# A change to a kernel

A Trainium2 kernel in raw Bass. Each change is traced through the code before it is run; then its result is given, and at the end why.

## The inputs

From the reference program:

~~~python
D_MODEL = 1024
BATCH = 1
SEQ = 256
DEPTH = 2
CHUNK = 64
Q_BLOCK = 128
RMS_EPS = 1e-6
D_FF = 2816
POOL_WINDOWS = (2, 4, 8, 16)
POOL_GROUP = D_MODEL // 8
POOL_WIDTH = POOL_GROUP * len(POOL_WINDOWS)
FOX_HEADS = 8
FOX_HEAD_DIM = D_MODEL // (2 * FOX_HEADS)
FOX_WIDTH = FOX_HEADS * FOX_HEAD_DIM
AB_IN = POOL_WIDTH + 3 * FOX_WIDTH + FOX_HEADS
AB_MIX = POOL_WIDTH + FOX_WIDTH
MLA_HEADS = 16
MLA_NOPE = 64
MLA_ROPE = 32
MLA_V = 64
MLA_Q_LORA = 256
MLA_KV_LORA = 128
MLA_IN = MLA_Q_LORA + MLA_KV_LORA + MLA_ROPE
ROPE_THETA = 10000.0
N_EVEN = (DEPTH + 1) // 2
N_ODD = DEPTH // 2
N_A_LAYERS = DEPTH // 2
N_B_LAYERS = DEPTH - N_A_LAYERS
EPS = 1e-6
NEG = -1e30
M_HEADS = 8
M_DV = D_MODEL // M_HEADS
M_DQK = M_DV // 2
M_CHUNK = 64
N_QH = 16
N_KVH = 4
HEAD_DIM = 64
CMP_BLOCK = 32
CMP_STRIDE = 16
CMP_HIDDEN = 256
SEL_BLOCK = 64
SEL_TOPK = 16
WINDOW = 512
Q_BLOCK_2 = 64
FORCE_SCORE = 1e4
_drawn_inputs = setup_inputs
def setup_inputs(seed=0):
    out = dict(first_inputs(seed))
    for name, value in second_inputs(seed + 1).items():
        if name != "x":
            out[name + "_2"] = value
    return out
def setup_inputs(seed=0):
    import zlib
    import numpy as np
    out = dict(_drawn_inputs(seed))
    spreads = {}
    factors = {'mla_q_norm': 6.131,
     'mla_kv_norm': 4.02,
     'ffn_norm_2': 3.245,
     'a_g_head_2': 5.45,
     'kv_norm_2': 8.0,
     'cmp_pe_2': 8.0,
     'k_norm_2': 8.0,
     'b_q_norm_2': 8.0}
    for name, (base, spread) in spreads.items():
        noise = np.random.default_rng([zlib.crc32(name.encode()), seed]).standard_normal(out[name].shape)
        drawn = base * np.exp(spread * noise) if base else spread * noise
        out[name] = __import__('jax').numpy.asarray(drawn.astype(out[name].dtype))
    for name, factor in factors.items():
        out[name] = (out[name] * factor).astype(out[name].dtype)
    return out
~~~

## The kernel

This version passes the check below. Parts that the changes do not touch are left out, as marked.

~~~python
from contextlib import ExitStack
import numpy as np
import concourse.bass as bass
from concourse import mybir
F32 = mybir.dt.float32
F32R = mybir.dt.float32r
I32 = mybir.dt.int32
ALU = mybir.AluOpType
ACT = mybir.ActivationFunctionType
AX = mybir.AxisListType
P = 128
S = 256
NT = S // P
D = 1024
KC = D // P
F = 2816
EPS = 1e-6
# ... lines 18 to 24 left out
NQ, NKV, HD = 16, 4, 64
CMP_BLOCK, CMP_STRIDE, CMP_HID = 32, 16, 256
# ... lines 27 to 30 left out
ARENA = 8224
# ... lines 32 to 36 left out
_at = 0
for _name, _n in (("ident", P), ("pick", 8), ("tri", S),
                  ("cmp_mask", 2 * CP), ("cmp_row_ok", 2), ("inv_count", 4 * PADT), ("inv_freq", ROPE // 2),
                  ("neg_half", 16), ("halves", 2)):
# ... lines 41 to 47 left out
        at, n = CONST[name]
# ... lines 49 to 53 left out
    for at, g in MASKS.values():
# ... lines 55 to 69 left out
GAIN_ROWS = {}
_at = 0
for _name, _n in (("norm_ffn", 32), ("norm_mix", 16), ("ffn_norm_2", 32), ("mix_norm_2", 16), ("kv_norm_2", 8),
                  ("mla_q_norm", 2), ("mla_kv_norm", 1), ("pool_scale", 4), ("a_g_head_2", 8), ("k_norm_2", 3),
                  ("b_q_norm_2", 1)):
    GAIN_ROWS[_name] = (_at, _n)
# ... lines 76 to 78 left out
KINDS = (0, 1, 2)
def unit(src, cut, half):
    return dict(src=src, cut=cut, half=half)
def mixer_units(W):
    def cols(w, c0):
        return unit(w[:, c0:c0 + 256].rearrange("(c p) n -> p c n", p=P), "cols", (KC, P))
    def rows(w, k0, nk, c0, n):
# ... lines 86 to 91 left out
    fox = [[cols(ab, 0), cols(ab, 256), cols(ab, 512)], [cols(ab, 768), cols(ab, 1024), cols(ab, 1280)],
           [rows(ab, 0, 4, 1536, 512), rows(ab, 4, 4, 1536, 512), o(abo, 0)], [o(abo, 1), o(abo, 2), o(abo, 3)]]
    mi, qb, kvb, mo = W["mla_w_in"], W["mla_w_q_b"], W["mla_w_kv_b"], W["mla_w_out"]
    last_q = unit(qb[:, 1024:1536].rearrange("(c p) n -> p c n", p=P), "one", (2, 512))
    mla = [[rows(mi, 0, 4, 0, MLA_IN), rows(mi, 4, 4, 0, MLA_IN), wide(qb, 0, 1024)],
           [last_q, wide(kvb, 0, 2048), o(mo, 0)], [o(mo, 1), o(mo, 2), o(mo, 3)]]
# ... lines 98 to 105 left out
    kv = [[g(0, 0), g(0, 1), g(1, 0)], [g(1, 1), g(2, 0), g(2, 1)], [c1(0, 0), c1(0, 1), c1(1, 0)],
          [c1(1, 1), None, None]]
    b, bo = W["b_w_in_2"], W["b_w_out_2"]
    q = lambda i: rows(b, 2 * i, 2, 0, D)
    nsa = [[q(0), q(1), q(2)], [q(3), o(bo, 0), o(bo, 1)], [None, o(bo, 2), o(bo, 3)]]
    return dict(fox=fox, mla=mla, mlstm=mls, kv=kv, nsa=nsa)
PHASES = ("ffn0", "fox", "ffn1", "ffn2", "mla", "ffn3", "ffn4", "mlstm", "ffn5", "kv", "ffn6", "nsa", "ffn7")
DOWN_BASE = 2
NSA_GROUP = 6
UNITS = {"fox": 3 * FOX_H // 4, "mla": 3 * MLA_H // 4, "nsa": NKV * NSA_GROUP}
BASE = {"fox": 0, "mla": UNITS["fox"], "nsa": UNITS["fox"] + UNITS["mla"]}
class Stream:
    def __init__(self, units):
# ... lines 119 to 126 left out
        self.count, self.slot_last, self.landing, self.raw_last, self.done = {}, {}, {}, {}, {}
# ... lines 128 to 139 left out
        for u in KINDS:
            n, last, raw, raw_before = 0, {}, [0, 0], [0, 0]
# ... lines 142 to 149 stand in the diff
                        continue
                    n += 1
# ... lines 152 to 155 left out
                    else:
                        self.slot_last[tile, u] = last.get(t)
                        last[t] = self.done[tile, u]
                if x is not None:
                    raw_before[b % 2] = n
# ... lines 161 to 188 stand in the diff
    units = mixer_units(W)
    stream = Stream(units)
    n_of, slot_last, landing, raw_last, done_at = (stream.count, stream.slot_last, stream.landing, stream.raw_last,
                                                   stream.done)
    ctx = ExitStack()
    with ctx:
        def sb(name, shape, dt=F32):
            return ctx.enter_context(nc.sbuf_tensor(name, shape, dt))
        def sem(name):
            return ctx.enter_context(nc.semaphore(name))
        raw = sb("raw", [P, 2, 3, 2048])
        wh = sb("wh", [P, 2, 3, 1024], F32R)
        wl = sb("wl", [P, 2, 3, 1024], F32R)
        h = sb("h", [P, NT, D])
        y = sb("y", [P, NT, D])
        xh = sb("xh", [P, KC, S], F32R)
        xl = sb("xl", [P, KC, S], F32R)
        mh = sb("mh", [P, KC, S], F32R)
        ml = sb("ml", [P, KC, S], F32R)
# ... lines 208 to 214 stand in the diff
        arena = sb("arena", [P, ARENA])
        small_h = sb("small_h", [P, NSMALL], F32R)
        small_l = sb("small_l", [P, NSMALL], F32R)
        w2 = sb("w2", [P, 2, 2, HD])
        st = sb("st", [P, 208])
        A = [ctx.enter_context(nc.psum_tensor(f"A{i}", [P, 512], F32)) for i in range(4)]
        G = [ctx.enter_context(nc.psum_tensor(f"G{i}", [P, 512], F32)) for i in range(2)]
        X = [ctx.enter_context(nc.psum_tensor(f"X{i}", [P, 512], F32)) for i in range(2)]
# ... lines 223 to 225 left out
        def cut(buf, at, *shape):
            n = int(np.prod(shape))
            flat = buf[:, at:at + n]
            if len(shape) == 1:
                return flat
            names = "abcd"[:len(shape)]
            return flat.rearrange(f"p ({' '.join(names)}) -> p {' '.join(names)}", **dict(zip(names, shape)))
# ... lines 233 to 235 left out
        ident, tri = cst("ident"), cst("tri")
# ... lines 237 to 250 left out
        sumsq, meansq, rstd, rstd2 = stat(2), stat(2), stat(2), stat(2)
# ... lines 252 to 258 left out
        x_landed = [sem(f"x_landed{t}") for t in range(NT)]
        masks_landed = sem("masks_landed")
        const_landed, rows_landed, small_landed, w2_landed = (sem("const_landed"), sem("rows_landed"),
                                                              sem("small_landed"), sem("w2_landed"))
        gfin_landed = sem("gfin_landed")
        gain0_landed, gain0_turned = sem("gain0_landed"), sem("gain0_turned")
        rows_turned, gain_ready = sem("rows_turned"), sem("gain_ready")
        small_hi, small_ready = sem("small_hi"), sem("small_ready")
        raw_landed = [[sem(f"raw{p}{u}_landed") for u in KINDS] for p in (0, 1)]
        hi_done = [sem(f"hi{u}_done") for u in KINDS]
        lo_done = [sem(f"lo{u}_done") for u in KINDS]
        used = [sem(f"used{u}") for u in KINDS]
        h_ready, sq_done, ms_ready, rstd_ready = sem("h_ready"), sem("sq_done"), sem("ms_ready"), sem("rstd_ready")
        turned = sem("turned")
        xhi_done, xlo_done, acc_done = sem("xhi_done"), sem("xlo_done"), sem("acc_done")
        sig_ready, gated_done, hid_done = sem("sig_ready"), sem("gated_done"), sem("hid_done")
        hid_turned, hidh_done, hidl_done = sem("hid_turned"), sem("hidh_done"), sem("hidl_done")
        stored = sem("stored")
        tlin_out, small_done, row_out = sem("tlin_out"), sem("small_done"), sem("row_out")
        small_sum, small_out = sem("small_sum"), sem("small_out")
        dve_chain, act_chain, pool_chain = sem("dve_chain"), sem("act_chain"), sem("pool_chain")
        st_ready, e_done, w_done, pv_done, o_out = (sem("st_ready"), sem("e_done"), sem("w_done"), sem("pv_done"),
                                                    sem("o_out"))
        o_turned, o_hi, o_lo, qk_turned, qk_out_a, qk_out_v = (sem("o_turned"), sem("o_hi"), sem("o_lo"), sem("qk_turned"),
                                                               sem("qk_out_a"), sem("qk_out_v"))
        mx_ready, mx_pow = sem("mx_ready"), sem("mx_pow")
        unit_s, unit_m, unit_e, unit_t = sem("unit_s"), sem("unit_m"), sem("unit_e"), sem("unit_t")
        unit_et, unit_pv, unit_n = sem("unit_et"), sem("unit_pv"), sem("unit_n")
        ev = {}
        def event(name):
            if name not in ev:
                ev[name] = sem(name)
            return ev[name]
        T0 = stream.first
        UP = PADT + S
        rows_in, masks_in, small_in = cut(arena, 3264, S), cut(arena, 3264 + S, 6 * P), cut(arena, 4288, NSMALL)
# ... lines 295 to 299 left out
        fox = dict(u=cut(arena, 0, 4, UP), s1=cut(arena, 1088, 4, UP), s2=cut(arena, 2176, 4, UP),
                   q=[x[:].rearrange("p (a c) s -> p a (c s)", a=2)[:, :, 0:2 * S] for x in (xh, xl)], q_in=cut(arena, 3264, 4, S), k_in=cut(arena, 4288, 4, S),
                   k=([x[:].rearrange("p a (b s) -> p (a b) s", b=2) for x in (hidh, hidl)],
                      [mh[:, 4:KC, :], ml[:, 4:KC, :]]),
                   v=cut(arena, 5312, NT, FOX_H, HD + 1),
                   pw=cut(arena, 6352, 4, P), diff=cut(arena, 6864, 4, S), o=cut(yf, 1024, NT, FOX_H * HD),
                   z=cut(yf, 0, 16), e=cut(yf, 16, 16), logf=cut(yf, 32, 16), nz=cut(yf, 64, 16),
                   fix=cut(yf, 512, 64), bf=stat(FOX_H))
        mla = dict(q=cut(arena, 0, NT, MLA_H * QK), k=cut(arena, 3072, NT, MLA_H * QK),
                   v=cut(arena, 6144, NT, MLA_H, MLA_V + 1),
                   cin=cut(yf, 0, NT, MLA_IN), cn=cut(yf, 832, NT, Q_LORA + KV_LORA),
                   o=cut(arena, 0, NT, MLA_H * QK)[:, :, 0:MLA_H * MLA_V], eps=stat(NT), rq=stat(NT),
                   cos=cut(st, pair_at, NT, 16), sin=cut(st, pair_at + 32, NT, 16), ss=stat(NT, 2), ms=stat(NT, 2), rs=stat(NT, 2),
                   rs_in=cut(yf, 1600, NT, 16), rc_in=cut(yf, 1632, NT, 16), ang=cut(yf, 1664, NT, 16),
                   turn=cut(yf, 1696, NT, 16), kr=cut(yf, 1760, NT, ROPE),
                   t1=cut(work, 0, 16, 16), t2=cut(work, 256, 16, 16), pos=stat(2), posi=stat(2))
        mls = dict(q=cut(arena, 0, 4, S), k=cut(arena, 1024, 4, S), v=cut(arena, 2048, NT, ML_H, ML_DV + 1),
                   og=cut(arena, 4112, KC, S), o=cut(arena, 6160, NT, ML_H, ML_DV + 1),
                   z=cut(yf, 0, NT, 16), F=cut(yf, 32, NT, 8), e=cut(yf, 48, NT, 8), logf=cut(yf, 64, NT, 8),
                   nz=cut(yf, 80, NT, 8), R=cut(yf, 96, NT, 8), den=cut(yf, 112, NT, 8),
# ... lines 320 to 325 stand in the diff
                   kvc=cut(arena, 3712, NT, 8, P), cT=cut(arena, 5760, 8, S),
                   hkr=cut(work, 0, 2, CMP_HID), hk=cut(work, 512, 2, 2, 60), kcn=cut(work, 2100, P),
                   blk=cut(work, 0, 16, 60), ksw=cut(work, 1024, NT, 8, HD),
                   qd=cut(arena, 0, 16, 2, HD), q=cut(arena, 3712, NT, D), g=cut(arena, 5760, NT, 48),
                   sq=cut(arena, 6112, NT, 4, HD), sq0=cut(arena, 6624, NT, 4, HD), pc=cut(arena, 5856, NT, 4, CP),
                   cPT=cut(arena, 3216, NT, P), tmp=cut(work, 2048, 4, HD), o=y[:],
                   ss=cut(st, pair_at, 32), ms=cut(st, pair_at + 32, 32), rs=stat(32))
# ... lines 333 to 335 left out
        def raw_view(block, u):
            spec = stream.blocks[block][u]
            if spec == "ffn":
                shape = (2, D) if u == 2 else (KC, 256)
            else:
                shape = tuple(spec["src"].shape[1:])
            return raw[:, block % 2, u, 0:shape[0] * shape[1]].rearrange("p (c n) -> p c n", c=shape[0])
# ... lines 343 to 360 left out
        def prepare_hi(tile, u, turn=None):
            if tile >= stream.tiles or not stream.real(tile, u):
# ... lines 363 to 369 stand in the diff
            nc.scalar.activation(hi, r, ACT.Copy).then_inc(hi_done[u], 1)
# ... lines 371 to 430 left out
        def wait_half(eng, name, tile, u):
            by, n = done_at[T0[name] + tile, u]
            eng.wait_ge(used[by], n)
# ... lines 434 to 456 left out
        def _(sp):
            x_tiles = W["x"].rearrange("b (t p) n -> (b t) p n", p=P)
            for t in range(NT):
                sp.dma_start(h[:, t, :], x_tiles[t]).then_inc(x_landed[t], 16)
            def load(block_no, u, src, turn=None):
                at = 0 if turn is None else turn
                if raw_last[block_no, u]:
                    sp.wait_ge(lo_done[u], raw_last[block_no, u] + 4 * at)
# ... lines 465 to 471 stand in the diff
                sp.dma_start(masks_in, W["const"][:, NCONST:]).then_inc(masks_landed, 16)
                at = 0
                for name in list(GAIN_ROWS)[1:]:
                    first, n = GAIN_ROWS[name]
                    if name in ("k_norm_2", "b_q_norm_2"):
                        for d in (0, HD):
                            sp.dma_start(rows_in[first:first + n, d:d + HD], W[name]).then_inc(rows_landed, 16)
                            at += 16
                    else:
                        src = W[name]
                        if len(src.shape) == 1:
                            src = src.rearrange("(r p) -> r p", p=P)
                        elif src.shape[1] != P:
                            src = src.rearrange("a (r p) -> (a r) p", p=P)
                        sp.dma_start(rows_in[first:first + n, 0:P], src).then_inc(rows_landed, 16)
# ... lines 487 to 493 stand in the diff
                if name.startswith("ffn"):
                    f = int(name[3:])
                    if f < 4:
                        gate, up, down = (W[k][f // 2, f % 2] for k in ("ffn_w_gate", "ffn_w_up", "ffn_w_down"))
                    else:
                        w_in = W["ffn_w_in_2"][(f - 4) // 2, f % 2]
                        gate, up, down = w_in[:, 0:F], w_in[:, F:2 * F], W["ffn_w_out_2"][(f - 4) // 2, f % 2]
# ... lines 501 to 513 left out
            for t in range(NT):
                sp.wait_ge(h_ready, READY["out"][t])
                sp.dma_start(out_tiles[t], h[:, t, :]).then_inc(stored, 16)
            sp.wait_ge(stored, 16 * NT)
        @block.gpsimd
        def _(pool):
            def row(dram, n):
                return dram.rearrange("(a n) -> a n", a=1).to_broadcast([P, n])
            def small_loads():
# ... lines 523 to 527 left out
                pool.dma_start(fox["bf"], row(W["ab_b_forget"], FOX_H)).then_inc(small_landed, 16)
                pool.dma_start(mls["bif"], row(W["a_b_if_2"], 2 * ML_H)).then_inc(small_landed, 16)
                pool.dma_start(fox["pw"], W["pool_w"].rearrange("g p n -> p g n")).then_inc(small_landed, 16)
                pool.dma_start(w2[:], W["cmp_w2_2"].rearrange("k (c p) n -> p k c n", p=P)).then_inc(w2_landed, 16)
                pool.dma_start(mla["posi"].bitcast(I32), W["positions"].rearrange("b (t p) -> p (b t)", p=P), allow_slow_non_contiguous=True
                               ).then_inc(w2_landed, 16)
            def power(o, a, n, wait, count, done):
                pool.wait_ge(wait, count)
                nc.gpsimd.tensor_tensor(o, a, cst("neg_half")[0:a.shape[0], 0:n], ALU.pow).then_inc(done, 1)
            def squares(kvg):
                part = nsa["q"].rearrange("p t (h n) -> p t h n", n=HD)[:, :, 4 * kvg:4 * kvg + 4, :]
                nc.gpsimd.tensor_tensor(nsa["sq"], part, part, ALU.mult).then_inc(event("nsa_sq"), 1)
            chain = [0]
            def link(ins):
                chain[0] += 1
                ins.then_inc(pool_chain, 1)
                pool.wait_ge(pool_chain, chain[0])
            def trailing_means():
# ... lines 546 to 555 left out
                for g, w in enumerate(POOL_W):
# ... lines 557 to 559 left out
                link(last)
                link(G_.tensor_copy(df[:, :, 0:PADT], fix.rearrange("p (g n) -> p g n", g=4)))
# ... lines 562 to 570 stand in the diff
                    small_loads()
                if name == "fox":
                    trailing_means()
                if name == "mla":
                    power(mla["rs"].rearrange("p a b -> p (a b)"), mla["ms"].rearrange("p a b -> p (a b)"), 4, mx_ready, 1, mx_pow)
                if name == "mlstm":
                    for f in range(2):
                        part = slice(4 * f, 4 * f + 4)
                        pool.wait_ge(event("ml_ms"), f + 1)
                        nc.gpsimd.tensor_tensor(mls["d"][:, :, part], mls["a"][:, :, part],
# ... lines 581 to 588 stand in the diff
                    for kvg in range(NKV):
                        own = slice(8 * kvg, 8 * kvg + 8)
# ... lines 591 to 600 stand in the diff
                        for t in range(NT):
                            src = q[:, t, 4 * kvg:4 * kvg + 4, :].unsqueeze(2).to_broadcast([P, 4, 2, HD])
                            by = rs[:, 4 * t:4 * t + 4].unsqueeze(2).unsqueeze(3).to_broadcast([P, 4, 2, HD])
                            at = 8 * (kvg % 2) + 4 * t
                            nc.gpsimd.tensor_tensor(nsa["qd"][:, at:at + 4, :, :], src, by, ALU.mult
# ... lines 606 to 609 left out
        def _(pe):
# ... lines 611 to 614 left out
            def turn_stream(name, half):
# ... lines 616 to 618 left out
                else:
                    pe.wait_ge(h_ready, HALF_READY[name][half])
                for b in (2 * half, 2 * half + 1):
                    for i in range(2):
                        c = 2 * b + i
                        for t in range(NT):
                            last = nc.tensor.transpose(NB[b][:, i * S + t * P:i * S + (t + 1) * P],
                                                       h[:, t, c * P:(c + 1) * P], ident)
                    last.then_inc(turned, 1)
            def wait_chunk(name, i):
                pe.wait_ge(xlo_done, KC * TRANSPOSED[name] + i + 1)
# ... lines 630 to 636 stand in the diff
                    at = 0 if turn is None else 4 * turn
                    tile = base + 2 * b + half
                    for u in (0, 1):
                        pe.wait_ge(lo_done[u], n_of[tile, u] + at)
                    for i, c in enumerate(CHUNKS[4 * half:4 * half + 4]):
# ... lines 642 to 670 left out
                def wait_down(b, turn=None):
                    at = 0 if turn is None else 4 * turn
                    pe.wait_ge(lo_done[2], n_of[base + 2 * b + 1, 2] + at)
# ... lines 674 to 749 left out
            def rows(name, entry, banks, seen, total, firsts=False):
# ... lines 751 to 890 left out
            def fox_mixer():
                pe.wait_ge(gain_ready, 3)
# ... lines 893 to 953 left out
                    t = T0["mla"] + tile
# ... lines 955 to 1081 left out
                        t = T0["kv"] + tile
# ... lines 1083 to 1114 left out
            def compress_last():
# ... lines 1116 to 1123 left out
                nc.tensor.transpose(X[0][:, 448:508], nsa["kcn"][0:60, :], ident[0:60, 0:60]).then_inc(event("kv_kc"), 1)
# ... lines 1125 to 1226 left out
        def _(act):
            A_ = nc.scalar.activation
            chain = [0]
            def link(ins):
                chain[0] += 1
                ins.then_inc(act_chain, 1)
                act.wait_ge(act_chain, chain[0])
            act.dma_start(const[:], W["const"][:, 0:NCONST]).then_inc(const_landed, 16)
            first, n = GAIN_ROWS["norm_ffn"]
            act.dma_start(rows_in[first:first + n, 0:P], W["norm_ffn"].rearrange("a (r p) -> (a r) p", p=P)
                          ).then_inc(gain0_landed, 16)
# ... lines 1238 to 1247 stand in the diff
                act.wait_ge(turned, 4 * k + c // 2 + 1)
                if c % 2:
                    act.wait_ge(xlo_done, KC * k + CHUNKS.index(c - 1) + 1)
                A_(xh[:, c, :], NB[c // 2][:, c % 2 * S:(c % 2 + 1) * S], ACT.Copy,
                   scale=gcol(g, g0 + c)).then_inc(xhi_done, 1)
            def norm_stream(name):
                for i in range(4):
                    chunk_hi(name, i)
# ... lines 1256 to 1261 stand in the diff
                        act.wait_ge(h_ready, READY[name][t])
                    A_(y[:, t, :], h[:, t, :], ACT.Square, accum_out=sumsq[:, t:t + 1]).then_inc(sq_done, 1)
            def ffn(name):
                f, base = int(name[3:]), T0[name]
                def sigmoid(b, turn=None):
                    at = 0 if turn is None else 4 * turn
                    by, n = done_at[base + 2 * b + 1, 1]
                    act.wait_ge(used[by], n + at)
                    for t in range(NT):
                        A_(sig[:, t, :], GB[b % 2][t][:, 0:S], ACT.Sigmoid, scale=rstd[:, t:t + 1]).then_inc(sig_ready, 1)
# ... lines 1272 to 1276 left out
                def step(b, turn=None):
                    for u in (0, 1):
                        prepare_hi(base + 2 * b, u, turn)
                    sigmoid(b - 1, turn)
                    for u in (0, 1):
                        prepare_hi(base + 2 * b + 1, u, turn)
                    for half in (0, 1):
# ... lines 1284 to 1295 stand in the diff
                step(1)
# ... lines 1297 to 1307 left out
            def start(name):
# ... lines 1309 to 1311 left out
                act.wait_ge(rstd_ready, NT * NORM[name] + 2)
# ... lines 1313 to 1318 left out
            def exponents(name, n):
# ... lines 1320 to 1324 left out
                for l in range(4 // (t + 1)):
                    by = unscaled(heads[l // 2], t) if name == "nsa" and n < NSA_GROUP else 1.0
# ... lines 1327 to 1329 left out
            def turned_out(name, n):
# ... lines 1331 to 1333 left out
                A_(probs_t[:, n % 2, :], X[n % 2][:, :], ACT.Copy).then_inc(unit_et, 1)
# ... lines 1335 to 1341 left out
            A_(gain[:, 0:FIRST_GAINS], X[0][:, 0:FIRST_GAINS], ACT.Copy).then_inc(gain_ready, 1)
            act.wait_ge(gain_ready, 1)
            def small_weights():
                act.wait_ge(rows_turned, 1)
# ... lines 1346 to 1348 left out
                for i, name in enumerate(MASKS):
# ... lines 1350 to 1353 left out
                    else:
                        A_(dst[:, 2 * P:4 * P], src[:, P:], ACT.Copy)
# ... lines 1356 to 1362 stand in the diff
            def fox_mixer():
# ... lines 1364 to 1372 left out
                    prep("fox", tile + 2)
# ... lines 1374 to 1412 left out
            def mla_mixer():
# ... lines 1414 to 1419 left out
                for t in range(NT):
                    last = A_(mla["cin"][:, t, at:MLA_IN], G[t][:, at:MLA_IN], ACT.Copy, scale=rstd[:, t:t + 1])
# ... lines 1422 to 1426 left out
                act.wait_ge(event("mla_cin"), 2)
# ... lines 1428 to 1434 stand in the diff
                prep("mla", 3, (1,))
# ... lines 1436 to 1499 left out
                    prep("mlstm", tile + 2)
# ... lines 1501 to 1589 left out
            def with_compress():
                def gate(kind):
                    wait_half(act, "kv", *((5, 1), (7, 0))[kind])
                    A_(nsa["hkr"][0:60, kind, :], X[kind][0:60, 0:CMP_HID], ACT.Sigmoid).then_inc(event("kv_sig"), 1)
# ... lines 1594 to 1636 left out
            def nsa_mixer():
# ... lines 1638 to 1690 left out
                prep("nsa", 5, (2,))
                prep("nsa", 6, (0, 1))
# ... lines 1693 to 1700 stand in the diff
                        small_weights()
# ... lines 1702 to 1704 left out
        def _(dve):
            V = nc.vector
            chain = [0]
            def link(ins):
                chain[0] += 1
                ins.then_inc(dve_chain, 1)
                dve.wait_ge(dve_chain, chain[0])
# ... lines 1712 to 1716 left out
            def residual_bank(name, scale, q):
# ... lines 1718 to 1723 left out
                V.scalar_tensor_tensor(col, A[RES[q]][:, :], scale, col, ALU.mult, ALU.add).then_inc(h_ready, 1)
            def residual(name, scale):
# ... lines 1726 to 1741 stand in the diff
                dve.wait_ge(xhi_done, KC * k + i + 1)
                V.scalar_tensor_tensor(xl[:, c, :], NB[c // 2][:, c % 2 * S:(c % 2 + 1) * S], gcol(g, g0 + c),
                                       xh[:, c, :].bitcast(F32), ALU.mult, ALU.subtract).then_inc(xlo_done, 1)
            def norm_stream(name):
                n = NORM[name]
                before = BEFORE.get(name)
                for i in range(4):
# ... lines 1749 to 1763 stand in the diff
                                           small_h[:, c0:c0 + KC * n].bitcast(F32), ALU.subtract)
                last.then_inc(small_ready, 1)
            def ffn(name):
                f, base = int(name[3:]), T0[name]
# ... lines 1768 to 1784 left out
                def step(b, turn=None):
                    for u in (0, 1):
                        prepare_lo(base + 2 * b, u, turn)
                    hidden(b - 1, turn)
                    for u in (0, 1):
                        prepare_lo(base + 2 * b + 1, u, turn)
                    for half in (0, 1):
# ... lines 1792 to 1800 stand in the diff
                prep(name, 0, (2,))
                prep(name, 1, (2,))
# ... lines 1803 to 1808 stand in the diff
                        step(b, m)
# ... lines 1810 to 1813 left out
                if name in AFTER:
# ... lines 1815 to 1821 left out
            def maxima(name, n):
# ... lines 1823 to 1826 left out
                last = V.tensor_reduce(top, G[n % 2][:, :].rearrange("p (l s) -> p l s", l=count), AX.X, ALU.max, negate=True)
# ... lines 1828 to 1834 stand in the diff
                        by = nsa["rs"][:, heads[0]:heads[0] + 2].unsqueeze(2).to_broadcast([P, 2, 2])
                        pair = top.rearrange("p (h b) -> p h b", b=2)
                        last = V.tensor_tensor(pair, pair, by, ALU.mult)
# ... lines 1838 to 1854 left out
            def start(name):
                norm_stream(name)
                prep(name, 0, (2,))
                dve.wait_ge(rstd_ready, NT * NORM[name] + 2)
# ... lines 1859 to 1884 left out
                    for e in TLIN["fox"][3 * tile:3 * tile + 3]:
# ... lines 1886 to 1888 left out
                    prep("fox", tile + 2)
# ... lines 1890 to 1929 left out
            def mla_mixer():
# ... lines 1931 to 1933 left out
                for c in range(3):
                    g = gcol("mla_q_norm", c) if c < 2 else gcol("mla_kv_norm", 0)
                    dve.wait_ge(event("mla_c_hi"), c + 1)
# ... lines 1937 to 1943 stand in the diff
                last.then_inc(mx_ready, 1)
# ... lines 1945 to 1962 left out
                dve.wait_ge(mx_pow, 1)
                V.tensor_scalar(mla["rq"], mla["rs"][:, :, 0], QK ** -0.5, None, ALU.mult).then_inc(event("mla_rq"), 1)
# ... lines 1965 to 2016 left out
            def mlstm_mixer():
# ... lines 2018 to 2076 left out
                    prep("mlstm", tile + 2)
# ... lines 2078 to 2083 left out
                def measure(f):
# ... lines 2085 to 2092 left out
                    V.tensor_scalar(a_[:, :, part], a_[:, :, part], 1.0 / ML_DV, EPS, ALU.mult, ALU.add).then_inc(event("ml_ms"), 1)
# ... lines 2094 to 2116 left out
                for i in range(ML_H):
                    dve.wait_ge(e_done, i + 1)
                    V.tensor_tensor(PT[:, i % 2, :], PT[:, i % 2, :], X[i % 2][:, 0:TRI], ALU.mult).then_inc(w_done, 1)
# ... lines 2120 to 2140 left out
            def kv_stage():
# ... lines 2142 to 2154 left out
                ss = nsa["ss"][:, 0:16].rearrange("p (t g) -> p t g", t=NT)
# ... lines 2156 to 2187 left out
                V.tensor_scalar(nsa["ms"][:, 0:16], nsa["ss"][:, 0:16], 1.0 / HD, EPS, ALU.mult, ALU.add
                                ).then_inc(mx_ready, 1)
            def with_compress():
                def gate(kind):
                    dve.wait_ge(event("kv_sig"), kind + 1)
                    x = nsa["hkr"][0:60, kind, :]
# ... lines 2194 to 2200 stand in the diff
                    V.tensor_tensor(dup[:, :, d, :], k, wide(nsa["rs"][:, 0:16].unsqueeze(2), 16, HD), ALU.mult
                                    ).then_inc(event("kv_dup"), 1)
                prep("kv", 7)
                gate(0)
                prep("ffn6", 0, (1,))
                for i in range(4):
                    chunk_lo("ffn6", i)
                prep("ffn6", 1, (1,))
                prep("ffn6", 0, (0,))
                gate(1)
                dve.wait_ge(event("kv_k2sq"), 1)
                V.tensor_scalar(nsa["ms"][0:60, 16:17], nsa["ss"][0:60, 16:17], 1.0 / HD, EPS, ALU.mult, ALU.add
                                ).then_inc(mx_ready, 1)
# ... lines 2214 to 2220 stand in the diff
                last.then_inc(event("kv_kcn"), 1)
                for i in range(6, KC):
                    chunk_lo("ffn6", i)
                means(NORM["ffn6"])
            def nsa_mixer():
# ... lines 2226 to 2238 left out
                ss, ms, rs = nsa["ss"][:, 16:24], nsa["ms"][:, 16:24], nsa["ms"][:, 24:32]
                def query_sums(kvg):
# ... lines 2241 to 2244 left out
                    link(V.tensor_reduce(nsa["ss"][:, ring], sq.rearrange("p t h n -> p (t h) n"), AX.X, ALU.add))
                    V.tensor_scalar(nsa["ms"][:, ring], nsa["ss"][:, ring], 1.0 / HD, EPS, ALU.mult, ALU.add).then_inc(mx_ready, 1)
# ... lines 2247 to 2255 left out
                def compressed_scores(kvg):
# ... lines 2257 to 2261 left out
                        link(V.tensor_tensor(pc, src, wide(nsa["rs"][:, 0:8].rearrange("p (t h) -> p t h", t=NT).unsqueeze(3),
                                                           NT, 4, CP), ALU.mult))
# ... lines 2264 to 2266 left out
                    V.tensor_tensor(pcr, pcr, wide(ss.unsqueeze(2), 8, CP), ALU.subtract).then_inc(event("nsa_pl"), 1)
                def compressed_probs(kvg):
# ... lines 2269 to 2273 left out
                    V.tensor_tensor(pcr, pcr, wide(rs.unsqueeze(2), 8, CP), ALU.mult).then_inc(event("nsa_pc"), 1)
# ... lines 2275 to 2328 left out
                last = V.memset(fox[x][:, :, 0:PADT], 0.0)
# ... lines 2330 to 2337 stand in the diff
                    mixers[name]()
TURNED_BEFORE = {"fox": 0, "mla": 2, "nsa": 6}
def o_count(name, c):
    base = {"fox": 0, "mla": 8, "mlstm": 16, "nsa": 24}[name]
    if name == "mlstm" or name == "fox" and c < 4:
        return base + c + 1
    if name == "fox":
# ... lines 2345 to 2351 stand in the diff
    import concourse.bacc as bacc
    from concourse.bass_utils import run_bass_kernel_spmd
    nc = bacc.Bacc("TRN2", target_bir_lowering=False, num_devices=1)
    arrays, W = {}, {}
# ... lines 2356 to 2360 left out
        W[name] = given(name, a)
# ... lines 2362 to 2365 left out
        W[name] = W[name][0]
# ... lines 2367 to 2374 left out
~~~

## The check

Each version is built for the chip and then run in the instruction-level simulator with its race detector on. The run must end, and the outputs must be finite and agree with the reference within bounds. A version can fail by a data race, a semaphore race, a deadlock, NaN or inf, wrong values, a read of memory that it has not written, or a refusal by the build. The simulator fills memory that was never written with NaN and refuses most reads of bytes that still belong to an earlier tile.

## Change 1, to the kernel above

~~~diff
--- before.py
+++ after.py
@@ -142,8 +142,10 @@
             for b, block in enumerate(self.blocks):
                 x = block[u]
                 if x is not None:
-                    raw[b % 2] += 1
-                    self.landing[b, u] = 16 * raw[b % 2]
+                    for t in (0, 1):
+                        if t == 0 or b == 0 and u < 2:
+                            raw[b % 2] += 1
+                        self.landing[2 * b + t, u] = 16 * raw[b % 2]
                     self.raw_last[b, u] = raw_before[b % 2]
                 for t in (0, 1):
                     if x is None or (t == 1 and x != "ffn" and x["cut"] == "one"):
@@ -161,28 +163,23 @@
     def real(self, tile, u):
         return (tile, u) in self.count
 CHUNKS = (0, 2, 1, 3, 4, 6, 5, 7)
-NORMS = ("ffn0", "fox", "ffn1", "ffn2", "mla", "ffn3", "final", "ffn4", "mlstm", "ffn5", "kv", "ffn6", "nsa", "ffn7")
+NORMS = ("ffn0", "fox", "ffn1", "ffn2", "mla", "ffn3", "ffn4", "mlstm", "ffn5", "kv", "ffn6", "nsa", "ffn7")
 NORM = {name: n for n, name in enumerate(NORMS)}
-TRANSPOSED = {name: n for n, name in enumerate(x for x in NORMS if x != "final")}
+TRANSPOSED = {name: n for n, name in enumerate(NORMS)}
 RESIDUAL = {name: n for n, name in enumerate(x for x in PHASES if x != "kv")}
 READY, HALF_READY = {}, {}
 _at = 0
 for _name in NORMS:
     READY[_name] = (_at - 1, _at) if _at else (0, 0)
     HALF_READY[_name] = (_at - 2, _at) if _at else (0, 0)
-    if _name == "final":
-        _at += 2
-        READY["after_final"] = (_at - 1, _at)
-    elif _name != "kv":
+    if _name != "kv":
         _at += 4
-READY["ffn4"] = READY["after_final"]
-HALF_READY["ffn4"] = (READY["ffn4"][1],) * 2
 READY["out"] = (_at - 1, _at)
 RES = (0, 2, 1, 3)
 BEFORE = dict(zip(PHASES[1:], PHASES))
 AFTER = dict(zip(PHASES, PHASES[1:]))
 def joined(name):
-    return AFTER.get(name) if name not in ("ffn3", "kv") else None
+    return AFTER.get(name) if name != "kv" else None
 SMALL = {"fox_f": (0, FOX_H), "ml_if": (64, 2 * ML_H), "nsa_g": (192, 3 * NQ)}
 NSMALL = 192 + 8 * 48
 def blocks_program(nc, W, out):
@@ -208,7 +205,7 @@
         const = sb("const", [P, NCONST])
         const_r = sb("const_r", [P, P + 8 + 10 * P], F32R)
         gain = sb("gain", [P, NGAIN])
-        pe_col = sb("pe_col", [P, 2 * CMP_BLOCK // 2])
+        pe_col = sb("pe_col", [P, CMP_BLOCK + KC])
         work = sb("work", [P, 2304])
         hidh = sb("hidh", [P, 2, 2 * S], F32R)
         hidl = sb("hidl", [P, 2, 2 * S], F32R)
@@ -320,6 +317,8 @@
                    ssq=cut(yf, 128, NT, 8), a=cut(yf, 144, NT, 8), b=cut(yf, 160, NT, 8), c=cut(yf, 176, NT, 8),
                    d=cut(yf, 192, NT, 8), m=cut(yf, 208, NT, 8), top=cut(yf, 512, 2, P + S), li=cut(yf, 1280, S),
                    bif=stat(2 * ML_H), junk=cut(work, 1792, P), sc=cut(yf, 512, 4, S))
+        final = dict(by=cut(arena, 0, D), y=cut(arena, D, NT, D), ss=mla["ss"][:, 0, :], ms=mla["ms"][:, 0, :],
+                     rs=mla["rs"][:, 0, :], eps=mla["eps"])
         nsa = dict(kS=cut(arena, 0, NKV, S), kW=cut(arena, 1024, NKV, S), kC=cut(arena, 2048, NKV, CP),
                    vS=cut(arena, 2176, NT, NKV, HD + 1), vW=cut(arena, 2696, NT, NKV, HD + 1),
                    vC=cut(arena, 7168, NKV, 4, HD),
@@ -363,7 +362,7 @@
                 return
             r, hi, _ = half_views(tile, u)
             at = 0 if turn is None else turn
-            nc.scalar.wait_ge(raw_landed[tile // 2 % 2][u], landing[tile // 2, u] + 16 * at)
+            nc.scalar.wait_ge(raw_landed[tile // 2 % 2][u], landing[tile, u] + 16 * at)
             if slot_last[tile, u]:
                 by, n = slot_last[tile, u]
                 nc.scalar.wait_ge(used[by], n + 4 * at)
@@ -465,7 +464,13 @@
                 sp.dma_start(raw_view(block_no, u), src).then_inc(raw_landed[block_no % 2][u], 16)
             def ffn_block(gate, up, down, base, b, turn=None):
                 c0 = 256 * b if turn is None else 512 * turn + 256 * b
-                for u, w in ((0, gate), (1, up)):
+                if base + b == 0:
+                    for t in (0, 1):
+                        rows = slice(t * KC // 2, (t + 1) * KC // 2)
+                        for u, w in ((0, gate), (1, up)):
+                            sp.dma_start(raw_view(0, u)[:, rows, :], w.rearrange("(c p) n -> p c n", p=P)[:, rows, 0:256]
+                                         ).then_inc(raw_landed[0][u], 16)
+                for u, w in ((0, gate), (1, up)) if base + b else ():
                     load(base + b, u, w.rearrange("(c p) n -> p c n", p=P)[:, :, bass.ds(c0, 256)], turn)
                 load(base + b, 2, down[bass.ds(c0, 256), :].rearrange("(t p) n -> p t n", p=P), turn)
             def late_loads():
@@ -487,7 +492,9 @@
                         at += 16
                 sp.dma_start(rows_in[0:32, P:2 * P], W["cmp_pe_2"].rearrange("k (j e) d -> (k j) (e d)", e=2)
                                ).then_inc(rows_landed, 16)
-                at += 16
+                sp.dma_start(rows_in[32:32 + KC, P:2 * P], W["norm_final"].rearrange("(r p) -> r p", p=P)
+                             ).then_inc(rows_landed, 16)
+                at += 32
                 assert at == ROWS_COUNT
             for name in PHASES:
                 base = T0[name] // 2
@@ -562,9 +569,11 @@
                 G_.tensor_tensor(df, df, u[:, :, body], ALU.subtract).then_inc(event("fox_diff"), 1)
             pool.wait_ge(const_landed, 16)
             for n, name in enumerate(NORMS):
-                if name == "final":
+                if name == "ffn3":
                     pool.wait_ge(h_ready, READY["ffn3"][1])
-                    pool.dma_start(arena[:, 0:D], row(W["norm_final"], D)).then_inc(gfin_landed, 16)
+                    pool.dma_start(final["by"], row(W["norm_final"], D)).then_inc(gfin_landed, 16)
+                if name == "ffn4":
+                    power(final["rs"], final["ms"], NT, mx_ready, 2, mx_pow)
                 for t in range(NT):
                     power(rstd[:, t:t + 1], meansq[:, t:t + 1], 1, ms_ready, NT * n + t + 1, rstd_ready)
                 if n == 0:
@@ -581,8 +590,8 @@
                                                 cst("neg_half")[:, 0:8].rearrange("p (t n) -> p t n", t=NT), ALU.pow
                                                 ).then_inc(event("ml_pow"), 1)
                 if name == "kv":
-                    power(nsa["rs"][:, 0:16], nsa["ms"][:, 0:16], 16, mx_ready, 2, mx_pow)
-                    power(nsa["rs"][0:60, 16:17], nsa["ms"][0:60, 16:17], 1, mx_ready, 3, mx_pow)
+                    power(nsa["rs"][:, 0:16], nsa["ms"][:, 0:16], 16, mx_ready, 3, mx_pow)
+                    power(nsa["rs"][0:60, 16:17], nsa["ms"][0:60, 16:17], 1, mx_ready, 4, mx_pow)
                 if name == "nsa":
                     q = nsa["q"].rearrange("p t (h n) -> p t h n", n=HD)
                     pool.wait_ge(row_out, ROW_OUT["nsa"])
@@ -591,10 +600,10 @@
                         rs = nsa["rs"][:, own]
                         if kvg == 0:
                             squares(1)
-                        power(rs, nsa["ms"][:, 8 * (kvg % 2):8 * (kvg % 2) + 8], 8, mx_ready, 4 + kvg, mx_pow)
+                        power(rs, nsa["ms"][:, 8 * (kvg % 2):8 * (kvg % 2) + 8], 8, mx_ready, 5 + kvg, mx_pow)
                         if kvg == 0:
                             continue
-                        pool.wait_ge(mx_pow, 4 + kvg)
+                        pool.wait_ge(mx_pow, 5 + kvg)
                         pool.wait_ge(event("nsa_k_lo"), 2)
                         if kvg >= 2:
                             pool.wait_ge(event("nsa_qd_turned"), 2 * kvg - 2)
@@ -630,7 +639,7 @@
             def late_rows():
                 pe.wait_ge(rows_landed, ROWS_COUNT)
                 nc.tensor.transpose(X[0][:, 0:NGAIN], rows_in[0:NGAIN, 0:P], ident[0:NGAIN, 0:NGAIN])
-                nc.tensor.transpose(X[0][:, P:P + 32], rows_in[0:32, P:2 * P], ident[0:32, 0:32]).then_inc(rows_turned, 1)
+                nc.tensor.transpose(X[0][:, P:P + 40], rows_in[0:40, P:2 * P], ident[0:40, 0:40]).then_inc(rows_turned, 1)
             def ffn(name):
                 f, base = int(name[3:]), T0[name]
                 def gate_up(b, half, turn=None):
@@ -1238,10 +1247,6 @@
             def prep(name, tile, kinds=KINDS):
                 for u in kinds:
                     prepare_hi(T0[name] + tile, u)
-            def final_squares():
-                for t in range(NT):
-                    act.wait_ge(h_ready, READY["final"][t])
-                    A_(y[:, t, :], h[:, t, :], ACT.Square, accum_out=sumsq[:, t:t + 1]).then_inc(sq_done, 1)
             def chunk_hi(name, i):
                 k, c = TRANSPOSED[name], CHUNKS[i]
                 g, g0 = norm_gains(name)
@@ -1256,6 +1261,11 @@
                 squares(name)
                 for i in range(4, KC):
                     chunk_hi(name, i)
+                if name == "ffn4":
+                    for t in range(NT):
+                        act.wait_ge(event("final_y"), t + 1)
+                        A_(y[:, t, :], final["y"][:, t, :], ACT.Square, accum_out=final["ss"][:, t:t + 1]
+                           ).then_inc(event("row_sq"), 1)
             def squares(name):
                 for t in range(NT):
                     if NORM[name]:
@@ -1284,12 +1294,20 @@
                         prepare_hi(base + 2 * b + half, 2, turn)
                     hid_hi(b - 1, turn)
                 if name == "ffn0":
+                    chunk_hi(name, 0)
+                    chunk_hi(name, 1)
                     prep(name, 0, (0, 1))
+                    chunk_hi(name, 2)
+                    chunk_hi(name, 3)
                     prep(name, 1, (0, 1))
-                if name == "ffn6":
+                    squares(name)
+                    for i in range(4, KC):
+                        chunk_hi(name, i)
+                elif name == "ffn6":
                     with_compress()
                 else:
                     norm_stream(name)
+                if name != "ffn6":
                     prep(name, 0, (2,))
                     prep(name, 1, (2,))
                 act.wait_ge(rstd_ready, NT * NORM[name] + 2)
@@ -1356,7 +1374,7 @@
                         A_(decay, const[:, 0:S], ACT.Copy, scale=0.0)
                     last = A_(dst[:, 4 * P:], src[:, 2 * P:], ACT.Copy)
                 last.then_inc(gain_ready, 1)
-                A_(pe_col[:], X[0][:, P:P + 32], ACT.Copy).then_inc(gain_ready, 1)
+                A_(pe_col[:], X[0][:, P:P + 40], ACT.Copy).then_inc(gain_ready, 1)
                 act.wait_ge(small_landed, SMALL_COUNT)
                 for i, (c0, n) in enumerate(SMALL.values()):
                     A_(small_h[:, c0:c0 + KC * n], small_in[:, c0:c0 + KC * n], ACT.Copy).then_inc(small_hi, 1)
@@ -1428,7 +1446,7 @@
                 for t in range(NT):
                     for i, (c0, c1) in enumerate(((0, Q_LORA), (Q_LORA, Q_LORA + KV_LORA))):
                         A_(mla["cn"][:, t, c0:c1], mla["cin"][:, t, c0:c1], ACT.Square,
-                           accum_out=mla["ss"][:, t, i:i + 1]).then_inc(event("mla_sq"), 1)
+                           accum_out=mla["ss"][:, t, i:i + 1]).then_inc(event("row_sq"), 1)
                 act.wait_ge(event("mla_ang"), 2)
                 A_(mla["sin"], mla["rs_in"], ACT.Sin).then_inc(event("mla_cs"), 1)
                 A_(mla["cos"], mla["rc_in"], ACT.Sin).then_inc(event("mla_cs"), 1)
@@ -1693,8 +1711,6 @@
                 prep("nsa", 7, (0, 1))
             mixers = dict(fox=fox_mixer, mla=mla_mixer, mlstm=mlstm_mixer, kv=kv_stage, nsa=nsa_mixer)
             for name in PHASES:
-                if name == "ffn4":
-                    final_squares()
                 if name.startswith("ffn"):
                     ffn(name)
                     if name == "ffn0":
@@ -1726,16 +1742,24 @@
                 for q in range(3 if joined(name) else 4):
                     residual_bank(name, scale, q)
             def final_norm():
-                n = NORM["final"]
+                dve.wait_ge(mx_pow, 2)
                 for t in range(NT):
-                    dve.wait_ge(sq_done, NT * n + t + 1)
-                    V.tensor_scalar(meansq[:, t:t + 1], sumsq[:, t:t + 1], 1.0 / D, EPS, ALU.mult, ALU.add
-                                    ).then_inc(ms_ready, 1)
-                dve.wait_ge(gfin_landed, 16)
+                    last = V.scalar_tensor_tensor(h[:, t, :], h[:, t, :], final["rs"][:, t:t + 1], final["by"],
+                                                  ALU.mult, ALU.mult)
+                link(last)
+            def final_gained(t):
+                V.tensor_tensor(final["y"][:, t, :], h[:, t, :], final["by"], ALU.mult).then_inc(event("final_y"), 1)
+            def final_means():
                 for t in range(NT):
-                    dve.wait_ge(rstd_ready, NT * n + t + 1)
-                    V.scalar_tensor_tensor(h[:, t, :], h[:, t, :], rstd[:, t:t + 1], arena[:, 0:D], ALU.mult, ALU.mult
-                                           ).then_inc(h_ready, 1)
+                    dve.wait_ge(sq_done, NT * NORM["ffn4"] + t + 1)
+                    last = V.tensor_scalar(final["ms"][:, t:t + 1], sumsq[:, t:t + 1], 1.0 / D, EPS, ALU.mult, ALU.add)
+                    last.then_inc(mx_ready, 1) if t else link(last)
+                dve.wait_ge(mx_ready, 2)
+                link(V.tensor_scalar(final["eps"], final["ms"], EPS, None, ALU.mult))
+                for t in range(NT):
+                    dve.wait_ge(event("row_sq"), 4 + t + 1)
+                    V.scalar_tensor_tensor(meansq[:, t:t + 1], final["ss"][:, t:t + 1], 1.0 / D, final["eps"][:, t:t + 1],
+                                           ALU.mult, ALU.add).then_inc(ms_ready, 1)
             def chunk_lo(name, i):
                 k, c = TRANSPOSED[name], CHUNKS[i]
                 g, g0 = norm_gains(name)
@@ -1749,15 +1773,27 @@
                     if i == 2 and before and joined(before):
                         residual_bank(before, 0.5 if before.startswith("ffn") else 1.0, 3)
                     chunk_lo(name, i)
-                means(n)
-                for i in range(4, KC):
-                    chunk_lo(name, i)
+                if name != "ffn4":
+                    means(n)
+                    for i in range(4, KC):
+                        chunk_lo(name, i)
+                    return
+                dve.wait_ge(gfin_landed, 16)
+                dve.wait_ge(h_ready, READY["ffn4"][1])
+                for t in range(NT):
+                    chunk_lo(name, 4 + 2 * t)
+                    chunk_lo(name, 5 + 2 * t)
+                    final_gained(t)
+                final_means()
             def means(n):
                 for t in range(NT):
                     dve.wait_ge(sq_done, NT * n + t + 1)
                     V.tensor_scalar(meansq[:, t:t + 1], sumsq[:, t:t + 1], 1.0 / D, EPS, ALU.mult, ALU.add
                                     ).then_inc(ms_ready, 1)
             def small_weights():
+                dve.wait_ge(gain_ready, 3)
+                at = GAIN_ROWS["ffn_norm_2"][0]
+                V.tensor_tensor(gain[:, at:at + KC], gain[:, at:at + KC], pe_col[:, CMP_BLOCK:], ALU.mult)
                 for i, (c0, n) in enumerate(SMALL.values()):
                     dve.wait_ge(small_hi, i + 1)
                     last = V.tensor_tensor(small_l[:, c0:c0 + KC * n], small_in[:, c0:c0 + KC * n],
@@ -1792,9 +1828,16 @@
                         prepare_lo(base + 2 * b + half, 2, turn)
                     hid_lo(b - 1, turn)
                 if name == "ffn0":
+                    chunk_lo(name, 0)
+                    chunk_lo(name, 1)
                     prep(name, 0, (0, 1))
+                    chunk_lo(name, 2)
+                    chunk_lo(name, 3)
                     prep(name, 1, (0, 1))
-                if name == "ffn6":
+                    means(NORM[name])
+                    for i in range(4, KC):
+                        chunk_lo(name, i)
+                elif name == "ffn6":
                     with_compress()
                 else:
                     norm_stream(name)
@@ -1803,6 +1846,8 @@
                 dve.wait_ge(rstd_ready, NT * NORM[name] + 2)
                 link(V.tensor_tensor(rstd2, rstd, rstd, ALU.mult))
                 step(1)
+                if name == "ffn4":
+                    final_norm()
                 step(2)
                 with dve.Fori(0, LOOPS - 1) as m:
                     for b in (3, 4):
@@ -1828,7 +1873,7 @@
                 if name == "nsa" and n < NSA_GROUP:
                     link(last)
                     if n == 0:
-                        dve.wait_ge(mx_pow, 4)
+                        dve.wait_ge(mx_pow, 5)
                     if t:
                         last = V.tensor_scalar(top, top, unscaled(heads[0], t), None, ALU.mult)
                     else:
@@ -1937,7 +1982,7 @@
                     V.scalar_tensor_tensor(mlf[:, c * S:(c + 1) * S], MLA_C[c][:, 0:S], g,
                                            mhf[:, c * S:(c + 1) * S].bitcast(F32), ALU.mult, ALU.subtract
                                            ).then_inc(event("mla_c_lo"), 1)
-                dve.wait_ge(event("mla_sq"), 4)
+                dve.wait_ge(event("row_sq"), 4)
                 link(V.tensor_scalar(mla["eps"], meansq, EPS, None, ALU.mult))
                 for i, n in enumerate((Q_LORA, KV_LORA)):
                     last = V.scalar_tensor_tensor(mla["ms"][:, :, i], mla["ss"][:, :, i], 1.0 / n, mla["eps"], ALU.mult, ALU.add)
@@ -2194,7 +2239,7 @@
                     V.tensor_tensor(x, x, X[kind][0:60, 0:CMP_HID], ALU.mult).then_inc(event("kv_act"), 1)
                 prep("kv", 5, (2,))
                 prep("kv", 6)
-                dve.wait_ge(mx_pow, 2)
+                dve.wait_ge(mx_pow, 3)
                 k = nsa["ksw"].rearrange("p t g n -> p (t g) n")
                 dup = yf.rearrange("p (r d n) -> p r d n", d=2, n=HD)
                 for d in range(2):
@@ -2214,7 +2259,7 @@
                 prep("ffn6", 1, (0,))
                 for i in range(4, 6):
                     chunk_lo("ffn6", i)
-                dve.wait_ge(mx_pow, 3)
+                dve.wait_ge(mx_pow, 4)
                 for d in range(2):
                     last = V.tensor_scalar(nsa["kcn"][0:60, HD * d:HD * (d + 1)], X[0][0:60, 384:384 + HD],
                                            nsa["rs"][0:60, 16:17], None, ALU.mult)
@@ -2330,8 +2375,6 @@
             link(last)
             mixers = dict(fox=fox_mixer, mla=mla_mixer, mlstm=mlstm_mixer, kv=kv_stage, nsa=nsa_mixer)
             for name in PHASES:
-                if name == "ffn4":
-                    final_norm()
                 if name.startswith("ffn"):
                     ffn(name)
                 else:
@@ -2345,7 +2388,7 @@
         return base + 4 + CHUNKS.index(c - 4) + 1
     return base + CHUNKS.index(c) + 1
 ROW_OUT = {"mlstm": 2, "kv": 4, "nsa": 5}
-ROWS_COUNT = 16 * (len(GAIN_ROWS) - 1 + 2 + 1)
+ROWS_COUNT = 16 * (len(GAIN_ROWS) - 1 + 2 + 2)
 SMALL_COUNT = 16 * 6
 _OUT = (1, S, D)
 def kernel(**inputs):
~~~

### Trace

1. Hunks in order.
- Stream: `landing` becomes keyed by tile; block 0, units 0 and 1, counts two landings on `raw_landed[0][u]`.
- Phase tables: "final" leaves `NORMS`; `READY`, `HALF_READY`, `TRANSPOSED` are recomputed; `joined("ffn3")` becomes "ffn4".
- `pe_col` grows from 32 to 40 columns.
- New `final` views: arena 0..3072, and the mla statistics.
- `prepare_hi` waits `landing[tile, u]`.
- `ffn_block`: the first gate and up loads split into two DMAs each.
- `norm_final` rows go into `rows_in[32:40, P:2P]`; `ROWS_COUNT` grows.
- Pool: `by` is loaded at ffn3, a `power` is added at ffn4, and `mx_ready`/`mx_pow` numbers shift by one.
- PE: a transpose of 40 rows into X[0].
- ACT: `final_squares` removed, ffn0 reordered, second squares for ffn4, `mla_sq` renamed `row_sq`.
- DVE: `final_norm`, `final_gained`, `final_means`, gain product, ffn0 reordered, shifted waits.

2. Phase tables. `_at` is 0, 4, 8, 12, 16, 20 for ffn0 to ffn3, then ffn4 gets 24, mlstm 28, ffn5 32, kv and ffn6 36, nsa 40, ffn7 44, out 48. Six residuals of four increments precede ffn4, which gives 24. `final_norm` no longer increments `h_ready`, so the counts agree.

3. Arithmetic. The old scale was rs times (mean((h·g)²)·rs² + EPS)^-0.5, which equals (mean((h·g)²) + EPS/rs²)^-0.5. With `ms` = mean(h²)+EPS, `eps` = EPS·`ms` = EPS/rs². The new `meansq` is `ss`/D + `eps`, so `rstd` is the whole row scale over raw h. The column gain is `ffn_norm_2` times `norm_final`. The values hold.

4. Rows and gain. `at`: ten names, two of them loaded twice, give 12 DMAs, plus two, or 224; `ROWS_COUNT` = 16·(10+2+2) = 224. `pe_col[:, CMP_BLOCK:]` is 8 columns, the same as KC. DVE waits `gain_ready` 3, and the `pe_col` copy is the third increment, so both the gain and the columns are written first. The DVE product precedes `last.then_inc(small_ready, 1)` on the FIFO Vector queue, and ffn4 reads the gain many waits later. Rows 32..39 of columns P..2P have no other printed writer.

5. Space. raw 49152, wh and wl 49152, h and y 16384, four x/m buffers 32768, arena 32896, const_r 5664, work 9216, hidh and hidl 8192, small 4608, w2 1024, st 832, gain at 123 columns 492: 210380. The new `pe_col` is 160. `const` depends on CP and PADT, whose definitions are left out. From UP = 272, PADT is 16; kC's extent suggests CP = 32, so `const` is 556 columns, 2224 bytes. The sum is 212764 against about 208 KiB. It fits, though on inferred widths; growth is 32 bytes.

6. Does `final_norm` overwrite h while others read it? PE transposes: DVE passed `xhi_done` for all eight ffn4 chunks, each behind `turned`. ACT squares: DVE passed `sq_done` in `final_means`. DVE's own reads precede it, and the `link` waits in `final_means` cover them. `dve.wait_ge(mx_pow, 2)` orders `rs`; `gfin_landed` orders `by`. No reader is left.

7. Arena 0..3072. Pool waits `h_ready` 20 (`READY["ffn3"][1]`) before writing `by`, so mla's output has been consumed. `final["y"]` is DVE-written and then ACT-read behind `final_y`. The second Square rewrites `y[:, t, :]`; `final_y` follows `chunk_lo` waits on ACT chunks issued after the first squares. Whether hidden mlstm lines write this area early cannot be seen.

8. Counters. `mx_ready`: mla 1, final 2 (t=0 uses `link`), kv 3 and 4, nsa 5 to 8. The Pool powers match, and the printed `mx_pow` waits move with them. `row_sq`: 4 from mla, then 5 and 6, and the DVE wait is `4 + t + 1`. ACT's new wait on `final_y` needs only `chunk_lo` 4..7, whose `chunk_hi` come earlier on ACT. No cycle.

9. ffn0 order. ACT does hi 0 and 1, then weights; DVE does lo 0 and 1, then weights. `chunk_hi` for c=1 waits `xlo_done` 1 and for c=3 waits 2, both already possible. The ffn0 squares have no h wait of their own, but chunks 0..3 came from transposes of h in both tiles, so `turned` covers the load.

10. Split loads. SP issues, with nothing between them:
`for t in (0, 1):` ... `sp.dma_start(raw_view(0, u)[:, rows, :], ...).then_inc(raw_landed[0][u], 16)`.
For u=0 there are two DMAs, rows 0..3 and rows 4..7, both on `raw_landed[0][0]`. `landing[0, 0]` = 16 and `landing[1, 0]` = 32. ACT's tile 0 waits
`nc.scalar.wait_ge(raw_landed[tile // 2 % 2][u], landing[tile, u] + 16 * at)`, that is ≥ 16. `half_views` is left out; `gate_up` takes `CHUNKS[4 * half:4 * half + 4]`, so half 0 is rows 0..3 and needs the first DMA alone.

11. Can the ≥ 16 be met by the second DMA? Its 16 increments come from engines that finish independently. The Trainium skill's DMA page states that two DMAs in flight sharing one semaphore let an earlier threshold pass before the earlier DMA has fully landed, with one semaphore per in-flight slot as the rule. It also states that the issuing queue does not make completion FIFO. So 16 may be, for example, twelve increments of rows 0..3 and four of rows 4..7.

12. Does some line separate them? Ordinary loads pass `load`, where `sp.wait_ge(lo_done[u], raw_last[...])` holds the next DMA on that buffer until the previous one has been consumed, so two never share a threshold in flight. The new branch bypasses `load`, and nothing stands between its t=0 and t=1 DMAs. The other shared DMA semaphores whose waits are printed (`rows_landed`, `small_landed`, `stored`) are waited at their totals, and `x_landed` has one semaphore per tile. Only this new wait is at an intermediate value. u=1 is the same. The wait at 32 is a full total and safe.

13. Weighing. The arithmetic, counters and buffer reuse close. The intermediate wait of 16 on `raw_landed[0][0]` can be met by either DMA's increments; it is at the very start of the kernel and ahead of any other risk. The same gap could surface as unordered data in `raw`, but the ambiguous wait comes first. Remaining doubts are whether same-queue DMAs are taken as ordered by the detector, and the hidden lines. The forecast is a semaphore race on `raw_landed[0][u]`.

Verdict before the run: it fails with a semaphore race (chance of passing: 24 in 100).

### Result

The version failed with a semaphore race.

~~~text
SemaphoreRace: Activation (I-9326) waits for semaphore $114 raw00_landed >= 16, which can be met by SP (I-54) (incremented it to 16) and also by SP (I-56) (incremented it to 32): on hardware the wait may pass after either.
~~~

## Trying a fix

Steps 10 to 12 found this fault. `raw00_landed` is `raw_landed[0][0]`: Activation's wait for 16 is tile 0's, and SP's I-54 and I-56 are the two half loads that raise it to 16 and 32. The repair must count the second halves elsewhere; u=1 has the same slip.

~~~diff
--- before.py
+++ after.py
@@ -143,7 +143,6 @@
                 x = block[u]
                 if x is not None:
+                    raw[b % 2] += 1
                     for t in (0, 1):
-                        if t == 0 or b == 0 and u < 2:
-                            raw[b % 2] += 1
                         self.landing[2 * b + t, u] = 16 * raw[b % 2]
                     self.raw_last[b, u] = raw_before[b % 2]
@@ -363,5 +362,8 @@
             r, hi, _ = half_views(tile, u)
             at = 0 if turn is None else turn
-            nc.scalar.wait_ge(raw_landed[tile // 2 % 2][u], landing[tile, u] + 16 * at)
+            if tile == 1 and u < 2:
+                nc.scalar.wait_ge(stored, 32)
+            else:
+                nc.scalar.wait_ge(raw_landed[tile // 2 % 2][u], landing[tile, u] + 16 * at)
             if slot_last[tile, u]:
                 by, n = slot_last[tile, u]
@@ -470,5 +472,5 @@
                         for u, w in ((0, gate), (1, up)):
                             sp.dma_start(raw_view(0, u)[:, rows, :], w.rearrange("(c p) n -> p c n", p=P)[:, rows, 0:256]
-                                         ).then_inc(raw_landed[0][u], 16)
+                                         ).then_inc(stored if t else raw_landed[0][u], 16)
                 for u, w in ((0, gate), (1, up)) if base + b else ():
                     load(base + b, u, w.rearrange("(c p) n -> p c n", p=P)[:, :, bass.ds(c0, 256)], turn)
@@ -522,5 +524,5 @@
                 sp.wait_ge(h_ready, READY["out"][t])
                 sp.dma_start(out_tiles[t], h[:, t, :]).then_inc(stored, 16)
-            sp.wait_ge(stored, 16 * NT)
+            sp.wait_ge(stored, 32 + 16 * NT)
         @block.gpsimd
         def _(pool):
~~~

Tile 0 waits for 16 on `raw_landed[0][u]`, raised next only after `load` waits for `lo_done`. Both second halves count on the otherwise idle `stored`: tile 1 waits for their total, 32, and the output stores follow `h_ready`, so they cannot supply it; SP ends at 64. No semaphore is added. The risks are an unprinted use of `stored`, a different row split in the unprinted `half_views`, and a later fault in the ffn4 rework. Chance of passing: 77 in 100.

The patched version passed the check.

The run confirms that counting the second halves on `stored` removes the race; the patched version was not run on a chip. It cures the fault and keeps the split loads. It gives up a little overlap: tile 1's gate half also waits for the up half, since both wait for the total, 32. The same patch mends u=1. The try's "must count the second halves elsewhere" is too strong: tile 0 could also wait for both halves, or SP could issue the second halves only after the first have landed, but either gives up overlap. That `stored` has no unprinted use was a guess at left-out lines, and the build and the race detector met no objection.

## Why change 1 failed

The rule is in the message, and in the Trainium skill's DMA page: increments of two DMAs in flight mix, and issue order gives no completion order. A chip could be harmed: the threshold can be reached while part of rows 0..3 is stale, and ACT reads it.

In the kernel before the change one DMA filled the slot, and `load`'s `sp.wait_ge(lo_done[u], ...)` held the next one back.

The trace in hindsight. Steps 10 to 12 decided it, by the cause the message reports. Step 10's "with nothing between them" is false: the up DMA of rows 0..3 stands between the two gate DMAs; what is missing is a wait. Step 12's "Only this new wait is at an intermediate value" is false: the ordinary `raw_landed` waits of 16 times the load number, plus `16 * at` in loops, are intermediate too, each guarded by `lo_done`. Step 8's "needs only `chunk_lo` 4..7" is false as well: DVE also passes `dve.wait_ge(gfin_landed, 16)` and the `h_ready` wait before `final_y`; neither depends on ACT's new wait, so its "No cycle" stands. The result settles step 13's doubt: same-queue order did not satisfy the checker. Step 5 rested on inferred widths, step 7 on hidden mlstm lines, and step 10's rows on the left-out `half_views`; the patched version, which keeps those edits, met no objection there in the simulator.

To carry over. When one load is split into two DMAs so that work can start on the first part, check that a wait below the total is not on a semaphore both increment while in flight; count the second part on another semaphore, where its wait counts every increment that can be in flight, as the wait for 32 on `stored` does; or wait for the full total; or issue the second part only after the first has landed, or after the wait for it has passed.
